# A change to a kernel

A Trainium2 kernel in Tile. Each change is traced through the code before it is run; then its result is given, and at the end why.

## The inputs

From the reference program:

~~~python
D_MODEL = 2048
BATCH = 1
SEQ = 512
DEPTH = 1
CHUNK = 64
EPS = 1e-6
MIX_WIDTH = D_MODEL
SSD_HEAD_DIM = 64
SSD_INNER = MIX_WIDTH // 2
SSD_HEADS = SSD_INNER // SSD_HEAD_DIM
SSD_GROUPS = 2
SSD_STATE = 128
SSD_CONV = 4
SSD_CONV_DIM = SSD_INNER + 2 * SSD_GROUPS * SSD_STATE
FOX_HEAD_DIM = 64
FOX_INNER = MIX_WIDTH - SSD_INNER
FOX_HEADS = FOX_INNER // FOX_HEAD_DIM
Q_BLOCK = 128
PEER_HEADS = 8
PEER_N_KEYS = 128
PEER_N_EXPERTS = PEER_N_KEYS * PEER_N_KEYS
PEER_KEY_DIM = 256
PEER_TOPK = 16
PEER_TOKEN_BLOCK = 128
IN_SPLITS = (SSD_INNER, SSD_CONV_DIM, SSD_HEADS, FOX_INNER, FOX_INNER, FOX_INNER, FOX_HEADS)
IN_PROJ_DIM = sum(IN_SPLITS)
kernel_name = "hymba_ssd_fox_peer_block"
_drawn_inputs = setup_inputs
def setup_inputs(seed: int = 0) -> dict:
    key = jax.random.key(seed)
    ks = jax.random.split(key, 20)
    f32 = jnp.float32
    nrm = lambda k, shape: jax.random.normal(k, shape, f32)
    dt0 = jnp.exp(jax.random.uniform(ks[5], (SSD_HEADS,), f32, np.log(1e-3), np.log(1e-1)))
    return {
        "x": nrm(ks[0], (BATCH, SEQ, D_MODEL)),
        "ln1_w": 1.0 + 0.02 * nrm(ks[1], (D_MODEL,)),
        "w_in": nrm(ks[2], (D_MODEL, IN_PROJ_DIM)) * D_MODEL ** -0.5,
        "conv_w": nrm(ks[3], (SSD_CONV, SSD_CONV_DIM)) * SSD_CONV ** -0.5,
        "conv_b": 0.02 * nrm(ks[4], (SSD_CONV_DIM,)),
        "dt_bias": dt0 + jnp.log(-jnp.expm1(-dt0)),
        "a_log": jnp.log(jax.random.uniform(ks[6], (SSD_HEADS,), f32, 1.0, 16.0)),
        "d_skip": 1.0 + 0.1 * nrm(ks[7], (SSD_HEADS,)),
        "ssd_norm_w": 1.0 + 0.02 * nrm(ks[8], (SSD_INNER,)),
        "fox_f_bias": jnp.linspace(1.0, 6.0, FOX_HEADS, dtype=f32) + 0.1 * nrm(ks[9], (FOX_HEADS,)),
        "w_out": nrm(ks[10], (MIX_WIDTH, D_MODEL)) * MIX_WIDTH ** -0.5,
        "ln2_w": 1.0 + 0.02 * nrm(ks[11], (D_MODEL,)),
        "peer_wq": nrm(ks[12], (D_MODEL, PEER_HEADS * PEER_KEY_DIM)) * D_MODEL ** -0.5,
        "peer_k1": nrm(ks[13], (PEER_HEADS, PEER_N_KEYS, PEER_KEY_DIM // 2)) * (PEER_KEY_DIM // 2) ** -0.5,
        "peer_k2": nrm(ks[14], (PEER_HEADS, PEER_N_KEYS, PEER_KEY_DIM // 2)) * (PEER_KEY_DIM // 2) ** -0.5,
        "peer_u": nrm(ks[15], (PEER_N_EXPERTS, D_MODEL)) * D_MODEL ** -0.5,
        "peer_v": nrm(ks[16], (PEER_N_EXPERTS, D_MODEL)) * PEER_HEADS ** -0.5,
        "lnf_w": 1.0 + 0.02 * nrm(ks[17], (D_MODEL,)),
    }
def setup_inputs(seed=0):
    import zlib
    import numpy as np
    out = dict(_drawn_inputs(seed))
    spreads = {}
    factors = {'ssd_norm_w': 8.366, 'lnf_w': 22.492, 'ln2_w': 14.494}
    for name, (base, spread) in spreads.items():
        noise = np.random.default_rng([zlib.crc32(name.encode()), seed]).standard_normal(out[name].shape)
        drawn = base * np.exp(spread * noise) if base else spread * noise
        out[name] = __import__('jax').numpy.asarray(drawn.astype(out[name].dtype))
    for name, factor in factors.items():
        out[name] = (out[name] * factor).astype(out[name].dtype)
    return out
~~~

## The kernel

This version passes the check below. Parts that the changes do not touch are left out, as marked.

~~~python
from contextlib import ExitStack
import numpy as np
import concourse.bass as bass
import concourse.tile as tile
from concourse import mybir
from concourse.masks import make_identity
F32 = mybir.dt.float32
F32R = mybir.dt.float32r
BF16 = mybir.dt.bfloat16
U32 = mybir.dt.uint32
AF = mybir.ActivationFunctionType
OP = mybir.AluOpType
AX = mybir.AxisListType
PSUM = bass.MemoryType.PSUM
DRAM = bass.MemoryType.DRAM
P = 128
T = 512
NT = 4
D = 2048
KC = 16
EPS = 1e-6
H = 16
HD = 64
PH = 8
TOPK = 16
NE = 16384
DT = 3
DN = DT * P
GB = 4
TG = 32
NTG = DN // TG
NEG = -3.0e38
LATE = 11
G_FIRST = 0.6
G_LAST = 0.6
LAG = 1
SIDE0 = -20.0
SIDE = 1.6
CAND = [16, 8, 5, 4, 3, 2, 2, 2] + [1] * 8
COFF = [int(s) for s in np.cumsum([0] + CAND)]
NCAND = COFF[-1]
B_DTF, B_SSD, B_QK, NWT = 0, 1, 13, 29
def bcast(ap, offset, dims):
    return bass.AP(tensor=ap.tensor, offset=ap.offset + offset, ap=[[0, P]] + dims)
class K:
    def __init__(self, tc, io, out, stop=None, dbg=None):
        self.tc, self.nc, self.io, self.out = tc, tc.nc, io, out
        self.stop, self.dbg = stop, dbg or {}
    def pool(self, es, name, bufs=1, space=None, **kw):
        if space is not None:
            kw["space"] = space
        if space is not DRAM:
            kw["reuse_waits"] = "tile"
        return es.enter_context(self.tc.tile_pool(name=name, bufs=bufs, **kw))
    def wload(self, src, shape, eng):
        nc = self.nc
        br, bh, bl = self.w_bufs
        raw = self.wp.tile(shape, F32, name="w_raw", tag="w_raw", bufs=br)
        nc.sync.dma_start(raw, src)
        hi = self.wp.tile(shape, F32R, name="w_hi", tag="w_hi", bufs=bh)
        lo = self.wp.tile(shape, F32R, name="w_lo", tag="w_lo", bufs=bl)
        nc.scalar.activation(hi, raw, AF.Copy)
        sub = eng.tensor_sub(lo, raw, hi.bitcast(F32))
        if eng is nc.gpsimd:
            self.pace = sub.ins
        else:
            self.pace_v = sub.ins
        return hi, lo
    def wpieces(self, src, n, piece, engines=None):
        nk, w = piece
        for i, k0 in enumerate(range(0, n, nk)):
            eng = engines[i % len(engines)] if engines else self.nc.vector
            hi, lo = self.wload(src[:, k0:k0 + nk, :], [P, nk, w], eng)
            for k in range(nk):
                yield k0 + k, hi[:, k, :], lo[:, k, :]
    def project_t(self, src, Th, Tl, ps=None):
        nc = self.nc
        if ps is None:
            ps = self.pp.tile([P, T], F32, name="mm", tag="mm", bufs=4)
        for kc, wh, wl in self.wpieces(src, KC, (8, P)):
            nc.tensor.matmul(ps, wh, Th[:, kc, :], start=(kc == 0), stop=False)
            nc.tensor.matmul(ps, wh, Tl[:, kc, :], start=False, stop=False)
            nc.tensor.matmul(ps, wl, Th[:, kc, :], start=False, stop=(kc == KC - 1))
        return ps
    def project_n(self, src, Th, Tl):
        nc = self.nc
        ps = [self.pp.tile([P, 512], F32, name="mm", tag="mm", bufs=4) for _ in range(NT)]
        for kc, wh, wl in self.wpieces(src, KC, (2, 512)):
            for t in range(NT):
                s = slice(t * P, (t + 1) * P)
                nc.tensor.matmul(ps[t], Th[:, kc, s], wh, start=(kc == 0), stop=False)
                nc.tensor.matmul(ps[t], Th[:, kc, s], wl, start=False, stop=False)
                nc.tensor.matmul(ps[t], Tl[:, kc, s], wh, start=False, stop=(kc == KC - 1))
        return ps
    def rstd(self, pool, ss, n, w, tag):
        nc = self.nc
        v = pool.tile([P, w], F32, name="rs_v", tag=tag + "v", bufs=2)
        r = pool.tile([P, w], F32, name="rs_r", tag=tag + "r", bufs=2)
        q = pool.tile([P, w], F32, name="rs_q", tag=tag + "q", bufs=2)
        nc.vector.tensor_scalar(v, ss, 1.0 / n, EPS, op0=OP.mult, op1=OP.add)
        nc.gpsimd.tensor_tensor(r, v, self.mhalf[:, :w], op=OP.pow)
        nc.vector.tensor_mul(q, r, r)
        nc.vector.tensor_mul(q, q, v)
        nc.vector.tensor_scalar(q, q, -0.5, 1.5, op0=OP.mult, op1=OP.add)
        nc.vector.tensor_mul(r, r, q)
        return r
    def to_T(self, src, t, Th, Tl, k0=0, n=KC):
        nc = self.nc
        for b in range(0, n, 4):
            tp = self.pp.tile([P, 4, P], F32, name="tp", tag="tp", bufs=2)
            for j in range(4):
                nc.tensor.transpose(tp[:, j, :], src[:, (b + j) * P:(b + j + 1) * P], self.ident)
            hs = Th[:, k0 + b:k0 + b + 4, t * P:(t + 1) * P]
            nc.scalar.activation(hs, tp, AF.Copy)
            nc.vector.tensor_sub(Tl[:, k0 + b:k0 + b + 4, t * P:(t + 1) * P], tp, hs.bitcast(F32))
    def lnrow(self, w):
        r = self.bp.tile([P, D], F32, name="lnrow", tag="lnrow", bufs=1)
        self.nc.sync.dma_start(r, bcast(w, 0, [[1, D]]))
        return r
    def new_T(self):
        return (self.tpool.tile([P, KC, T], F32R, name="T_hi", tag="T_hi", bufs=1),
                self.tpool.tile([P, KC, T], F32R, name="T_lo", tag="T_lo", bufs=1))
    def build(self):
        tc, nc = self.tc, self.nc
        with ExitStack() as es:
            self.dp = self.pool(es, "dram", space=DRAM)
            self.cp = self.pool(es, "consts")
            self.pp = self.pool(es, "ps", space=PSUM)
            self.consts()
            with ExitStack() as es_mid:
                with ExitStack() as es2:
                    self.wp = self.pool(es2, "wpool")
                    self.w_bufs = (3, 3, 3)
                    self.tpool = self.pool(es2, "tpool")
                    with ExitStack() as es3:
                        self.bp = self.pool(es3, "big")
                        self.front()
                        if self.stop == "front":
                            return
                        self.mid_split()
                    self.mid_out(es_mid)
                self.t2 = self.pool(es, "t2")
                self.sx = self.pool(es, "sx")
                self.mid_norm()
            self.wp = self.pool(es, "wpool2")
            self.w_bufs = (3, 5, 5)
            with ExitStack() as es2:
                tk = self.pool(es2, "tk")
                top = self.scores(tk)
                steps = self.peer_prologue(tk, top)
            with ExitStack() as es2:
                self.peer(es2, steps)
    def dump(self, name, tile_ap):
        if name in self.dbg:
            self.nc.sync.dma_start(self.dbg[name], tile_ap)
    def consts(self):
        nc, io, cp = self.nc, self.io, self.cp
        self.ident = cp.tile([P, P], F32, name="ident")
        make_identity(nc, self.ident)
        self.identb = cp.tile([P, P], BF16, name="identb")
        nc.vector.tensor_copy(self.identb, self.ident)
        self.maskb = cp.tile([P, P], BF16, name="maskb")
# ... lines 163 to 165 left out
        self.maskT = cp.tile([P, P], F32, name="maskT")
# ... lines 167 to 169 left out
        self.iota = cp.tile([P, P], F32, name="iota")
        nc.gpsimd.iota(self.iota, pattern=[[1, P]], base=0, channel_multiplier=0,
                       allow_small_or_imprecise_dtypes=True)
        self.mhalf = cp.tile([P, 4], F32, name="mhalf")
        nc.vector.memset(self.mhalf, -0.5)
        self.convw = cp.tile([P, 12, 4], F32, name="convw")
        nc.scalar.dma_start(self.convw, io["conv_w"])
        self.convb = cp.tile([P, 12], F32, name="convb")
        nc.scalar.dma_start(self.convb, io["conv_b"])
        self.bias = cp.tile([64, 1], F32, name="bias")
# ... lines 180 to 182 left out
        self.sgn = cp.tile([64, 1], F32, name="sgn")
        nc.vector.memset(self.sgn[0:32, :], 1.0)
        nc.vector.memset(self.sgn[32:64, :], -1.0)
        self.alog = cp.tile([16, 1], F32, name="alog")
        nc.scalar.dma_start(self.alog, io["a_log"])
        self.dskip = cp.tile([P, H], F32, name="dskip")
        nc.scalar.dma_start(self.dskip, bcast(io["d_skip"], 0, [[1, H]]))
    def front(self):
        tc, nc, io = self.tc, self.nc, self.io
        Th, Tl = self.new_T()
        self.mixn = self.bp.tile([P, NT, 1024], F32, name="mixn", tag="mixn")
        self.mixf = self.bp.tile([P, 8, T], F32, name="mixf", tag="mixf")
        ln1 = self.lnrow(io["ln1_w"])
        with ExitStack() as es:
            xp = self.pool(es, "xp")
            for t in range(NT):
                xt = xp.tile([P, D], F32, name="xt", tag="xt", bufs=2)
                nc.sync.dma_start(xt, io["x"][t])
                jk = xp.tile([P, D], BF16, name="jk", tag="jk", bufs=2)
                ss = xp.tile([P, 1], F32, name="ss", tag="ss", bufs=2)
                nc.scalar.activation(jk, xt, AF.Square, accum_out=ss)
                r = self.rstd(xp, ss, D, 1, "n1")
                nc.vector.scalar_tensor_tensor(xt, xt, r, ln1, op0=OP.mult, op1=OP.mult)
                self.to_T(xt, t, Th, Tl)
            self.dtf(Th, Tl, xp)
        with ExitStack() as es:
            sp = self.pool(es, "ssd")
            for g in range(2):
                self.ssd(g, Th, Tl, sp)
        self.fox_v(Th, Tl)
        with ExitStack() as es:
            fp = self.pool(es, "fox")
            for hp in range(8):
                self.fox(hp, Th, Tl, fp)
        self.dump("mixn", self.mixn)
        self.dump("mixf", self.mixf)
    def dtf(self, Th, Tl, xp):
        nc, io, cp = self.nc, self.io, self.cp
        ps = self.project_t(io["wT"][B_DTF], Th, Tl)
        N = 64
        new = lambda n: xp.tile([N, T], F32, name=n, tag=n)
        v, e, s, s2, p = new("dv"), new("de"), new("dsx"), new("ds2"), new("dp")
        nc.vector.tensor_scalar(v, ps[:N, :], self.bias, self.sgn, op0=OP.add, op1=OP.mult)
        nc.vector.scalar_tensor_tensor(e, v, -1.0, v, op0=OP.mult, op1=OP.max)
        nc.scalar.activation(e, e, AF.Exp, scale=-1.0)
        nc.vector.tensor_scalar(s, e, 2.0, None, op0=OP.add)
        nc.vector.reciprocal(s, s)
        nc.vector.tensor_mul(s, s, e)
        nc.vector.tensor_mul(s2, s, s)
        nc.vector.tensor_scalar(p, s2, 1.0 / 19, None, op0=OP.mult)
        for c in (17, 15, 13, 11, 9, 7, 5, 3):
            nc.vector.scalar_tensor_tensor(p, p, 1.0 / c, s2, op0=OP.add, op1=OP.mult)
        nc.vector.scalar_tensor_tensor(p, p, 1.0, s, op0=OP.add, op1=OP.mult)
        nc.vector.tensor_scalar(p, p, 2.0, None, op0=OP.mult)
        sp = xp.tile([N, T], F32, name="softp")
        nc.vector.scalar_tensor_tensor(sp, v, 0.0, p, op0=OP.max, op1=OP.add)
        ab = xp.tile([N, T], F32, name="ab")
        nc.vector.memset(ab, 0.0)
        A = xp.tile([16, 1], F32, name="Aneg")
        nc.scalar.activation(A, self.alog, AF.Exp)
        nc.vector.tensor_scalar(e[0:16, :], sp[0:16, :], A, -1.0, op0=OP.mult, op1=OP.mult)
        ones = xp.tile([N, T], F32, name="ones", tag="ones")
        nc.vector.memset(ones, 1.0)
        for c in range(NT):
            s_ = slice(c * P, (c + 1) * P)
            nc.vector.tensor_tensor_scan(ab[0:16, s_], ones[0:16, s_], e[0:16, s_], 0.0,
                                         op0=OP.mult, op1=OP.add)
        nc.vector.tensor_tensor_scan(ab[32:48, :], ones[32:48, :], sp[32:48, :], 0.0,
                                     op0=OP.mult, op1=OP.subtract)
        self.rows = self.dp.tile([N, T], F32, name="rows")
        nc.scalar.dma_start(self.rows, ab)
        self.nab = cp.tile([P, NT, N], F32, name="nab")
        self.nsp = cp.tile([P, NT, N], F32, name="nsp")
        for src, dst in ((ab, self.nab), (sp, self.nsp)):
            tp = self.pp.tile([P, NT, N], F32, name="tp", tag="tp", bufs=2)
            for c in range(NT):
                nc.tensor.transpose(tp[:, c, :], src[:, c * P:(c + 1) * P], self.ident[:N, :N])
            nc.vector.tensor_copy(dst, tp)
        self.eac = cp.tile([P, NT, H], F32, name="eac")
        nc.scalar.activation(self.eac, self.nab[:, :, 0:16], AF.Exp)
        self.dump("ab", ab)
        self.dump("sp", sp)
    def conv(self, blk, ps, pool, tag):
        nc = self.nc
        acc = pool.tile([P, T], F32, name="cv_" + tag, tag="cv_" + tag, bufs=2 if tag == "x" else 1)
        w = lambda k: self.convw[:, blk, k:k + 1]
        nc.vector.tensor_scalar(acc, ps, w(3), self.convb[:, blk:blk + 1], op0=OP.mult, op1=OP.add)
        for k in range(3):
            n = 3 - k
            nc.vector.scalar_tensor_tensor(acc[:, n:], ps[:, :T - n], w(k), acc[:, n:],
                                           op0=OP.mult, op1=OP.add)
        nc.scalar.activation(acc, acc, AF.Silu)
        return acc
    def ssd(self, g, Th, Tl, sp):
        nc, io = self.nc, self.io
        wT = io["wT"]
        b0 = B_SSD + 6 * g
        R = 8
        CT = self.conv(10 + g, self.project_t(wT[b0 + 1], Th, Tl), sp, "C")
        BT = self.conv(8 + g, self.project_t(wT[b0], Th, Tl), sp, "B")
        Bn = sp.tile([P, NT, P], F32, name="Bn", tag="Bn")
        tp = self.pp.tile([P, NT, P], F32, name="tp", tag="tp", bufs=2)
# ... lines 285 to 287 left out
        xs = sp.tile([P, NT, 512], F32, name="xs", tag="xs")
        for j in range(4):
            xT = self.conv(4 * g + j, self.project_t(wT[b0 + 2 + j], Th, Tl), sp, "x")
            tp = self.pp.tile([P, NT, P], F32, name="tp", tag="tp", bufs=2)
# ... lines 292 to 298 left out
        nw = sp.tile([P, 512], F32, name="nw", tag="nw")
        nc.sync.dma_start(nw, bcast(io["ssd_norm_w"], g * 512, [[1, 512]]))
        ss = sp.tile([P, NT], F32, name="sss", tag="sss")
# ... lines 302 to 304 left out
        for c in range(NT):
            arow = sp.tile([P, R, P], F32, name="arow", tag="arow", bufs=1)
# ... lines 307 to 309 left out
            cd = sp.tile([P, R], F32, name="cd", tag="cd", bufs=2)
            dc = sp.tile([P, R], F32, name="dc", tag="dc", bufs=2)
# ... lines 312 to 317 left out
            cb = self.pp.tile([P, P], F32, name="at", tag="at", bufs=2)
            cs = slice(c * P, (c + 1) * P)
            nc.tensor.matmul(cb, BT[:, cs], CT[:, cs], start=True, stop=True)
            cbm = sp.tile([P, P], F32, name="cbm", tag="cbm", bufs=2)
            nc.vector.tensor_mul(cbm, cb, self.maskT)
            M = sp.tile([P, R, P], F32, name="M", tag="M", bufs=1)
            nc.vector.tensor_mul(M, arow, cbm[:, None, :].to_broadcast([P, R, P]))
            xdt = sp.tile([P, 512], F32, name="xdt", tag="xdt", bufs=1)
            nc.vector.tensor_mul(hv(xdt), hv(xs[:, c, :]), hb(dtn))
            yd = self.pp.tile([P, 512], F32, name="at", tag="at", bufs=2)
# ... lines 328 to 330 left out
            y = sp.tile([P, 512], F32, name="y", tag="y", bufs=2)
            nc.vector.tensor_mul(hv(y), hv(xs[:, c, :]), hb(self.dskip[:, g * R:(g + 1) * R]))
            nc.vector.tensor_add(y, y, yd)
            if c:
                yo = self.pp.tile([P, 512], F32, name="at", tag="at", bufs=2)
                nc.tensor.matmul(yo, CT[:, cs], prev, start=True, stop=True)
                tmp = sp.tile([P, 512], F32, name="yt", tag="yt", bufs=1)
                nc.vector.tensor_mul(hv(tmp), hv(yo), hb(self.eac[:, c, g * R:(g + 1) * R]))
                nc.vector.tensor_add(y, y, tmp)
            if c < NT - 1:
                nc.vector.tensor_mul(hv(xdt), hv(xdt), hb(dc))
                st = self.pp.tile([P, 512], F32, name="at", tag="at", bufs=2)
                nc.tensor.matmul(st, Bn[:, c, :], xdt, start=True, stop=True)
                new = sp.tile([P, 512], F32, name="prev", tag="prev", bufs=2)
# ... lines 345 to 356 left out
    def fox_v(self, Th, Tl):
        nc = self.nc
        self.vn = self.bp.tile([P, NT, 1024], F32, name="vn", tag="vn")
        for i in range(2):
            ps = self.project_n(self.io["wN"][2 + i], Th, Tl)
            for t in range(NT):
                nc.scalar.activation(self.vn[:, t, i * 512:(i + 1) * 512], ps[t], AF.Copy)
    def fox(self, hp, Th, Tl, fp):
        nc, io = self.nc, self.io
        q = fp.tile([P, T], F32, name="fq", tag="fq", bufs=2)
        k = fp.tile([P, T], F32, name="fk", tag="fk", bufs=2)
        nc.scalar.activation(q, self.project_t(io["wT"][B_QK + 2 * hp], Th, Tl), AF.Copy, scale=HD ** -0.5)
        nc.scalar.activation(k, self.project_t(io["wT"][B_QK + 2 * hp + 1], Th, Tl), AF.Copy)
        yT = self.pp.tile([P, T], F32, name="mm", tag="mm", bufs=4)
        for hh in range(2):
            h = 2 * hp + hh
            rs = slice(hh * HD, (hh + 1) * HD)
            crow = fp.tile([P, T], F32, name="crow", tag="crow", bufs=2)
            nc.sync.dma_start(crow, bcast(self.rows, (32 + h) * T, [[1, T]]))
            pT = fp.tile([P, NT, T], F32, name="pT", tag="pT", bufs=2)
            for t in range(NT):
                qe = (t + 1) * P
                S = self.pp.tile([P, T], F32, name="at", tag="at", bufs=2)
                ts_ = slice(t * P, qe)
                nc.tensor.matmul(S[:, :qe], q[rs, ts_], k[rs, :qe], start=True, stop=False,
                                 skip_group_check=True)
                nc.tensor.matmul(S[:, ts_], self.identb, self.maskb, start=False, stop=True,
                                 skip_group_check=True)
                pr = fp.tile([P, T], F32, name="pr", tag="pr", bufs=3)
                nc.vector.scalar_tensor_tensor(pr[:, :qe], S[:, :qe], self.nab[:, t, 32 + h:33 + h],
                                               crow[:, :qe], op0=OP.add, op1=OP.subtract)
                mx = fp.tile([P, 1], F32, name="mx", tag="mx", bufs=4)
                nc.vector.tensor_reduce(mx, pr[:, :qe], axis=AX.X, op=OP.max, negate=True)
                sm = fp.tile([P, 1], F32, name="sm", tag="sm", bufs=4)
                nc.scalar.activation(pr[:, :qe], pr[:, :qe], AF.Exp, bias=mx, accum_out=sm)
                nc.vector.reciprocal(sm, sm)
                nc.vector.tensor_scalar(pr[:, :qe], pr[:, :qe], sm, None, op0=OP.mult)
                tp = self.pp.tile([P, NT, P], F32, name="tp", tag="tp", bufs=2)
                for c in range(t + 1):
                    nc.tensor.transpose(tp[:, c, :], pr[:, c * P:(c + 1) * P], self.ident)
                nc.scalar.activation(pT[:, :t + 1, ts_], tp[:, :t + 1, :], AF.Copy)
                for c in range(t + 1):
                    nc.tensor.matmul(yT[rs, ts_], self.vn[:, c, h * HD:(h + 1) * HD], pT[:, c, ts_],
                                     start=(c == 0), stop=(c == t), skip_group_check=True)
        nc.vector.tensor_copy(self.mixf[:, hp, :], yT)
    def mid_split(self):
        nc = self.nc
        self.mixT = Th, Tl = self.new_T()
        for t in range(NT):
            self.to_T(self.mixn[:, t, :], t, Th, Tl, 0, 8)
        for c in range(8):
            nc.scalar.activation(Th[:, 8 + c, :], self.mixf[:, c, :], AF.Copy)
            nc.vector.tensor_sub(Tl[:, 8 + c, :], self.mixf[:, c, :], Th[:, 8 + c, :].bitcast(F32))
    def mid_out(self, es):
        nc, io = self.nc, self.io
        mp = self.mp = self.pool(es, "mid", side="right")
        self.ln2 = mp.tile([P, D], F32, name="ln2")
        nc.sync.dma_start(self.ln2, bcast(io["ln2_w"], 0, [[1, D]]))
        self.x1d = [self.dp.tile([P, D], F32, name=f"x1d{t}") for t in range(NT)]
        self.x1 = x1 = [mp.tile([P, D], F32, name=f"x1_{t}") for t in range(NT)]
        self.ss2 = ss = [mp.tile([P, 4], F32, name=f"ss2_{t}") for t in range(NT)]
        for dc in range(4):
            cs = slice(dc * 512, (dc + 1) * 512)
            for t in range(NT):
                nc.sync.dma_start(x1[t][:, cs], io["x"][t][:, cs])
            ps = self.project_n(io["wo"][dc], *self.mixT)
            for t in range(NT):
                nc.vector.tensor_add(x1[t][:, cs], x1[t][:, cs], ps[t])
                nc.scalar.dma_start(self.x1d[t][:, cs], x1[t][:, cs])
                jk = mp.tile([P, 512], BF16, name="jk2", tag="jk2", bufs=2)
                nc.scalar.activation(jk, x1[t][:, cs], AF.Square, accum_out=ss[t][:, dc:dc + 1])
    def mid_norm(self):
        nc, mp, x1 = self.nc, self.mp, self.x1
        self.T2 = [self.t2.tile([P, KC, DN], F32R, name=f"T2{n}") for n in "hl"]
        self.T3 = [self.sx.tile([P, KC, P], F32R, name=f"T3{n}", tag="row", bufs=2) for n in "hl"]
        self.h2n = self.sx.tile([P, D], F32, name="h2n")
        for t in range(NT):
            sm = mp.tile([P, 1], F32, name="sm2", tag="sm2", bufs=2)
            nc.vector.reduce_sum(sm, self.ss2[t], axis=AX.X)
            r = self.rstd(mp, sm, D, 1, "n2")
            o = self.h2n if t == DT else x1[t]
            nc.vector.scalar_tensor_tensor(o, x1[t], r, self.ln2, op0=OP.mult, op1=OP.mult)
            if t < DT:
                self.to_T(o, t, *self.T2)
            else:
                self.to_T(o, 0, *self.T3)
    def scores(self, tk):
        nc, io = self.nc, self.io
        kT = self.sx.tile([P, 16, P], F32, name="kT", tag="S", bufs=4)
        nc.sync.dma_start(kT, io["kT"])
        v = [tk.tile([P, PH, 2, TOPK], F32, name=f"tk_v{t}") for t in range(NT)]
        iu = [tk.tile([P, PH, 2, TOPK], U32, name=f"tk_iu{t}") for t in range(NT)]
        for c4 in range(4):
            qp = [self.pp.tile([P, DN], F32, name="mm", tag="mm", bufs=4) for _ in range(4)]
            q3 = self.pp.tile([P, 512], F32, name="at", tag="at", bufs=2)
            for kc, wh, wl in self.wpieces(io["wq"][c4], KC, (2, 512), (nc.vector, nc.gpsimd)):
                f, l = kc == 0, kc == KC - 1
                for j in range(4):
                    c = slice(j * P, (j + 1) * P)
                    nc.tensor.matmul(qp[j], wh[:, c], self.T2[0][:, kc, :], start=f, stop=False)
                    nc.tensor.matmul(qp[j], wh[:, c], self.T2[1][:, kc, :], start=False, stop=False)
                    nc.tensor.matmul(qp[j], wl[:, c], self.T2[0][:, kc, :], start=False, stop=l)
                nc.tensor.matmul(q3, self.T3[0][:, kc, :], wh, start=f, stop=False)
                nc.tensor.matmul(q3, self.T3[0][:, kc, :], wl, start=False, stop=False)
                nc.tensor.matmul(q3, self.T3[1][:, kc, :], wh, start=False, stop=l)
            qn = tk.tile([P, 512], F32, name="qn", tag="tk_oh", bufs=5)
            nc.scalar.activation(qn, q3, AF.Copy)
            tp = self.pp.tile([P, 4, P], F32, name="tp", tag="tp", bufs=2)
            for j in range(4):
                nc.tensor.transpose(tp[:, j, :], qn[:, j * P:(j + 1) * P], self.ident)
            for j in range(4):
                hh = c4 * 4 + j
                q = tk.tile([P, T], F32, name="pq", tag="tk_oh", bufs=5)
                nc.scalar.activation(q[:, :DN], qp[j], AF.Copy)
                nc.scalar.activation(q[:, DN:], tp[:, j, :], AF.Copy)
                sp = self.pp.tile([P, NT, P], F32, name="at", tag="at", bufs=2)
                for t in range(NT):
                    nc.tensor.matmul(sp[:, t, :], q[:, t * P:(t + 1) * P], kT[:, hh, :], start=True, stop=True)
                S = tk.tile([P, NT, P], F32, name="S", tag="tk_oh", bufs=5)
                nc.scalar.activation(S, sp, AF.Copy)
                for t in (3, 0, 1, 2):
                    self.top16(tk, S[:, t, :], v[t][:, hh // 2, hh % 2, :], iu[t][:, hh // 2, hh % 2, :], "mr1")
        return v, iu
    def top16(self, pool, S, v, i, tag):
        nc = self.nc
        w = S.shape[-1]
        s2 = pool.tile([P, w], F32, name="mr", tag=tag, bufs=2)
        nc.vector.max(out=v[:, 0:8], in_=S)
        nc.vector.max_index(out=i[:, 0:8], in_max=v[:, 0:8], in_values=S)
        nc.vector.match_replace(out=s2, in_to_replace=v[:, 0:8], in_values=S, imm_value=NEG)
        nc.vector.max(out=v[:, 8:16], in_=s2)
        nc.vector.max_index(out=i[:, 8:16], in_max=v[:, 8:16], in_values=s2)
    def topk(self, t, up, v, iu, res):
        nc = self.nc
        new = lambda n, shape, dt=F32, b=1: up.tile(shape, dt, name=n, tag=n, bufs=b)
# ... lines 492 to 496 left out
        for src, dst in ((v, cand), (ix, code)):
# ... lines 498 to 523 left out
        sm = new("tk_sm", [P, PH])
        nc.vector.reduce_sum(sm, g, axis=AX.X)
# ... lines 526 to 533 left out
    def gates(self, t, up, res):
        nc = self.nc
        new = lambda n, shape, dt=F32, b=1: up.tile(shape, dt, name=n, tag=n, bufs=b)
# ... lines 537 to 542 left out
        def turn():
            tp = self.pp.tile([P, 3, P], F32, name="tp", tag="tp", bufs=2)
            for j, src in enumerate((fi[:, 0, :], fi[:, 1, :], res["g"])):
                nc.tensor.transpose(tp[:, j, :], src, self.ident)
            nc.scalar.activation(tr, tp, AF.Copy)
        yield 1.0, turn
        yield None, None
        for p in range(P // TG):
            gb = [self.sx.tile([P, 64, TG], F32, name="gb", tag="S", bufs=4) for _ in range(2)]
            for k4 in range(0, TG, 4):
                A = up.tile([P, 4, P], F32, name="ga_A", tag="tk_oh", bufs=5)
                B = up.tile([P, 4, P], F32, name="ga_B", tag="tk_oh", bufs=5)
# ... lines 555 to 560 left out
                def mm(A=A, B=B, k4=k4, gb=gb, p=p):
                    tag = "at" if k4 % 8 else "tp"
                    ps = self.pp.tile([P, 4, P], F32, name=tag, tag=tag, bufs=2)
                    for k in range(4):
                        nc.tensor.matmul(ps[:, k, :], B[:, k, :], A[:, k, :], start=True, stop=True)
                    for i in range(2):
                        nc.scalar.activation(gb[i][:, :, k4:k4 + 4],
                                             ps[:, :, i * 64:(i + 1) * 64].rearrange("p k n -> p n k"), AF.Copy)
                    if k4 + 4 == TG:
                        for i in range(2):
                            nc.scalar.dma_start(self.Gd[:, t * (P // TG) + p, i * 64:(i + 1) * 64, :], gb[i])
                yield 1.6, mm
    def gather(self):
        nc, io = self.nc, self.io
        act = self.cp.tile([P, P], F32, name="act")
        def rows(src, j):
            row = self.sx.tile([P, D], F32, name="row", tag="row", bufs=2)
            with self.tc.issue_after(self.pace):
                nc.gpsimd.indirect_dma_start(out=row, out_offset=None, in_=src,
                                             in_offset=bass.IndirectOffsetOnAxis(ap=self.idx3[:, j:j + 1], axis=0))
            return row
        def dot(row, j):
            nc.vector.scalar_tensor_tensor(row, row, 1.0, self.h2n, op0=OP.mult, op1=OP.mult,
                                           accum_out=act[:, j:j + 1])
        def add(row, j):
            nc.vector.scalar_tensor_tensor(self.x2[DT], row, act[:, j:j + 1], self.x2[DT],
                                           op0=OP.mult, op1=OP.add)
        for src, use in ((io["u"], dot), (io["v"], add)):
# ... lines 589 to 599 left out
    def peer_init(self):
        self.NG = P // GB
        self.Gd = self.dp.tile([P, NTG, P, TG], F32, name="Gd")
        self.Ad = {}
        self.idx3 = self.cp.tile([P, P], U32, name="idx3")
        self.g3 = self.cp.tile([P, P], F32, name="g3")
        self.ga = None
        self.left = 2 * P
        self.todo = LATE * GB * (G_FIRST + G_LAST) + (self.NG - LATE) * GB * 2
        self.owed = 0.0
    def tick(self, share=1.0):
        self.todo -= share
        if self.ga is None:
            return
        self.owed += share * self.left / max(self.todo - 2, 1)
        while self.owed >= 1 and self.left:
            self.owed -= 1
            self.left -= 1
            next(self.ga, None)
    def up(self, gi, engines, side=None):
        nc = self.nc
        Th, Tl = self.T2
        A = self.sx.tile([P, GB, DN], F32, name="A", tag="A", bufs=2)
        for i in range(GB):
            ps = self.pp.tile([P, DN], F32, name="at", tag="at", bufs=2) if side is None else \
                self.pp.tile([P, DN], F32, name="mm", tag="mm", bufs=4)
# ... lines 626 to 634 left out
    def peer_prologue(self, tk, top):
# ... lines 636 to 657 left out
        m, state, later = main(), {"due": SIDE0, "on": True}, []
        def side():
            for w in later[:]:
                w[0] -= 1
# ... lines 662 to 674 left out
        with self.tc.manual_schedule(engines={nc.tensor.engine}):
            while state["on"]:
                A = self.up(gi, (nc.gpsimd,), side)
                self.Ad[gi] = self.dp.tile([P, GB, DN], F32, name=f"Ad{gi}")
# ... lines 679 to 681 left out
    def down(self, gi, A, fu, share=1.0):
        nc, io = self.nc, self.io
        G = fu.tile([P, NTG, GB, TG], F32, name="G", tag="G", bufs=1)
# ... lines 685 to 687 left out
        Wh = fu.tile([P, GB, DN], F32R, name="Wh", tag="Wh", bufs=2)
        Wl = fu.tile([P, GB, DN], F32R, name="Wl", tag="Wl", bufs=2)
        nc.scalar.activation(Wh, A, AF.Copy)
        nc.vector.tensor_sub(Wl, A, Wh.bitcast(F32))
        rows = io["v"][gi * GB * P:(gi + 1) * GB * P, :].rearrange("(b p) d -> p b d", p=P)
        for dc in range(4):
# ... lines 694 to 696 left out
            for t in range(DT):
                ps = self.pp.tile([P, 512], F32, name="mm", tag="mm", bufs=4)
# ... lines 699 to 706 left out
    def peer(self, es, first):
        nc, io = self.nc, self.io
        fu = self.pool(es, "fu")
        self.x2 = [self.sx.tile([P, D], F32, name="x2", tag="S", bufs=4) for _ in range(NT)]
        for t in range(NT):
            nc.scalar.dma_start(self.x2[t], self.x1d[t])
        before = None
        for gi in range(first, self.NG):
            A = self.up(gi, (nc.vector, nc.gpsimd))
# ... lines 716 to 718 left out
        for gi in range(first):
            A = self.sx.tile([P, GB, DN], F32, name="A", tag="A", bufs=2)
# ... lines 721 to 726 left out
        lnf = self.sx.tile([P, D], F32, name="lnf", tag="row", bufs=2)
        nc.scalar.dma_start(lnf, bcast(io["lnf_w"], 0, [[1, D]]))
        for t in (DT,) + tuple(range(DT)):
            x2 = self.x2[t]
            sm = fu.tile([P, 1], F32, name="sm3", tag="sm3", bufs=2)
            jk = self.sx.tile([P, D], BF16, name="jk3", tag="row", bufs=2)
# ... lines 733 to 736 left out
def build(tc, io, out, stop=None, dbg=None):
    K(tc, io, out, stop, dbg).build()
def layout(a):
# ... lines 740 to 750 left out
    t3 = lambda m: m.reshape(KC, P, -1).transpose(1, 0, 2)
# ... lines 752 to 755 left out
    out["wo"] = np.stack([t3(f["w_out"][:, i * 512:(i + 1) * 512]) for i in range(4)])
# ... lines 757 to 770 left out
def kernel(**inputs):
# ... lines 772 to 774 left out
    arrays, io = {}, {}
    for name, a in layout(inputs).items():
        arrays[f"in_{name}_dram"] = a
        io[name] = nc.dram_tensor(f"in_{name}_dram", a.shape, mybir.dt.from_np(a.dtype),
                                  kind="ExternalInput").ap()
    out = nc.dram_tensor("out_0_dram", (NT, P, D), F32, kind="ExternalOutput").ap()
# ... lines 781 to 785 left out
~~~

## The check

Each version is built for the chip and then run in the instruction-level simulator with its race detector on. The run must end, and the outputs must be finite and agree with the reference within bounds. A version can fail by a data race, a semaphore race, a deadlock, NaN or inf, wrong values, a read of memory that it has not written, or a refusal by the build. The simulator fills memory that was never written with NaN and refuses most reads of bytes that still belong to an earlier tile. Tile gives a tile its slot at its first write; tiles of one tag take their slots in the order in which the code first writes them, while other ready work may be reordered; a deadlock over slots is found when the kernel is built. The race detector takes semaphore waits and drains, with what follows from them, as order. Queue order serves between TensorE's matmuls and transposes, except in the row-tile case below; on another engine it does not order a compute instruction's write after an earlier compute instruction's read, whatever the distance. It also counts as data races, when nothing orders them, two engines on one PSUM bank and 32-partition quadrant, reads included; two matmuls from different row tiles of one tiling mode into one bank and quadrant; and two Pool instructions in which different Q7 cores both read or both write the same 16 partitions, the cores being counted from each operand's start partition. A wait on an engine's compute instruction covers its earlier compute instructions. Most reads of SBUF or PSUM bytes last written under another tensor's name are refused, padding included.

## Change 1, to the kernel above

~~~diff
--- before.py
+++ after.py
@@ -73,16 +73,17 @@
             hi, lo = self.wload(src[:, k0:k0 + nk, :], [P, nk, w], eng)
             for k in range(nk):
                 yield k0 + k, hi[:, k, :], lo[:, k, :]
-    def project_t(self, src, Th, Tl, ps=None):
-        nc = self.nc
-        if ps is None:
-            ps = self.pp.tile([P, T], F32, name="mm", tag="mm", bufs=4)
+    def project_t(self, src, Th, Tl, slot=None):
+        nc = self.nc
+        ps = self.pp.tile([P, T], F32, name="mm", tag="mm", bufs=4)
         for kc, wh, wl in self.wpieces(src, KC, (8, P)):
             nc.tensor.matmul(ps, wh, Th[:, kc, :], start=(kc == 0), stop=False)
             nc.tensor.matmul(ps, wh, Tl[:, kc, :], start=False, stop=False)
             nc.tensor.matmul(ps, wl, Th[:, kc, :], start=False, stop=(kc == KC - 1))
+            if slot and kc % 4 == 3:
+                slot()
         return ps
-    def project_n(self, src, Th, Tl):
+    def project_n(self, src, Th, Tl, slot=None):
         nc = self.nc
         ps = [self.pp.tile([P, 512], F32, name="mm", tag="mm", bufs=4) for _ in range(NT)]
         for kc, wh, wl in self.wpieces(src, KC, (2, 512)):
@@ -91,6 +92,8 @@
                 nc.tensor.matmul(ps[t], Th[:, kc, s], wh, start=(kc == 0), stop=False)
                 nc.tensor.matmul(ps[t], Th[:, kc, s], wl, start=False, stop=False)
                 nc.tensor.matmul(ps[t], Tl[:, kc, s], wh, start=False, stop=(kc == KC - 1))
+            if slot:
+                slot(kc)
         return ps
     def rstd(self, pool, ss, n, w, tag):
         nc = self.nc
@@ -134,12 +137,9 @@
                     self.tpool = self.pool(es2, "tpool")
                     with ExitStack() as es3:
                         self.bp = self.pool(es3, "big")
-                        self.front()
-                        if self.stop == "front":
-                            return
-                        self.mid_split()
-                    self.mid_out(es_mid)
-                self.t2 = self.pool(es, "t2")
+                        with ExitStack() as es_fox:
+                            self.front(es_fox)
+                            self.mid(es_mid, es)
                 self.sx = self.pool(es, "sx")
                 self.mid_norm()
             self.wp = self.pool(es, "wpool2")
@@ -187,33 +187,42 @@
         nc.scalar.dma_start(self.alog, io["a_log"])
         self.dskip = cp.tile([P, H], F32, name="dskip")
         nc.scalar.dma_start(self.dskip, bcast(io["d_skip"], 0, [[1, H]]))
-    def front(self):
+    def front(self, es_fox):
         tc, nc, io = self.tc, self.nc, self.io
         Th, Tl = self.new_T()
         self.mixn = self.bp.tile([P, NT, 1024], F32, name="mixn", tag="mixn")
         self.mixf = self.bp.tile([P, 8, T], F32, name="mixf", tag="mixf")
-        ln1 = self.lnrow(io["ln1_w"])
         with ExitStack() as es:
             xp = self.pool(es, "xp")
             for t in range(NT):
-                xt = xp.tile([P, D], F32, name="xt", tag="xt", bufs=2)
-                nc.sync.dma_start(xt, io["x"][t])
-                jk = xp.tile([P, D], BF16, name="jk", tag="jk", bufs=2)
-                ss = xp.tile([P, 1], F32, name="ss", tag="ss", bufs=2)
-                nc.scalar.activation(jk, xt, AF.Square, accum_out=ss)
-                r = self.rstd(xp, ss, D, 1, "n1")
-                nc.vector.scalar_tensor_tensor(xt, xt, r, ln1, op0=OP.mult, op1=OP.mult)
-                self.to_T(xt, t, Th, Tl)
+                xt = xp.tile([P, D], F32, name="xt", tag="xt", bufs=3)
+                jk = xp.tile([P, 512], BF16, name="jk", tag="jk", bufs=2)
+                ss = xp.tile([P, 5], F32, name="ss", tag="ss", bufs=2)
+                for c in range(4):
+                    cs = slice(c * 512, (c + 1) * 512)
+                    nc.sync.dma_start(xt[:, cs], io["x"][t][:, cs])
+                    nc.scalar.activation(jk, xt[:, cs], AF.Square, accum_out=ss[:, c:c + 1])
+                if t == 0:
+                    ln1 = self.lnrow(io["ln1_w"])
+                nc.vector.reduce_sum(ss[:, 4:5], ss[:, 0:4], axis=AX.X)
+                r = self.rstd(xp, ss[:, 4:5], D, 1, "n1")
+                for c in range(4):
+                    cs = slice(c * 512, (c + 1) * 512)
+                    nc.vector.scalar_tensor_tensor(xt[:, cs], xt[:, cs], r, ln1[:, cs], op0=OP.mult, op1=OP.mult)
+                    self.to_T(xt[:, cs], t, Th, Tl, 4 * c, 4)
             self.dtf(Th, Tl, xp)
         with ExitStack() as es:
             sp = self.pool(es, "ssd")
             for g in range(2):
                 self.ssd(g, Th, Tl, sp)
         self.fox_v(Th, Tl)
-        with ExitStack() as es:
-            fp = self.pool(es, "fox")
-            for hp in range(8):
-                self.fox(hp, Th, Tl, fp)
+        fp = self.pool(es_fox, "fox")
+        self.fox_steps = self.fox(fp)
+        qk = self.fox_qk(0, Th, Tl, fp, None)
+        for hp in range(8):
+            self.fox_in = (hp,) + qk
+            if hp < 7:
+                qk = self.fox_qk(hp + 1, Th, Tl, fp, lambda: next(self.fox_steps, None))
         self.dump("mixn", self.mixn)
         self.dump("mixf", self.mixf)
     def dtf(self, Th, Tl, xp):
@@ -361,85 +370,121 @@
             ps = self.project_n(self.io["wN"][2 + i], Th, Tl)
             for t in range(NT):
                 nc.scalar.activation(self.vn[:, t, i * 512:(i + 1) * 512], ps[t], AF.Copy)
-    def fox(self, hp, Th, Tl, fp):
+    def fox_qk(self, hp, Th, Tl, fp, slot):
         nc, io = self.nc, self.io
         q = fp.tile([P, T], F32, name="fq", tag="fq", bufs=2)
         k = fp.tile([P, T], F32, name="fk", tag="fk", bufs=2)
-        nc.scalar.activation(q, self.project_t(io["wT"][B_QK + 2 * hp], Th, Tl), AF.Copy, scale=HD ** -0.5)
-        nc.scalar.activation(k, self.project_t(io["wT"][B_QK + 2 * hp + 1], Th, Tl), AF.Copy)
-        yT = self.pp.tile([P, T], F32, name="mm", tag="mm", bufs=4)
-        for hh in range(2):
+        nc.scalar.activation(q, self.project_t(io["wT"][B_QK + 2 * hp], Th, Tl, slot), AF.Copy, scale=HD ** -0.5)
+        nc.scalar.activation(k, self.project_t(io["wT"][B_QK + 2 * hp + 1], Th, Tl, slot), AF.Copy)
+        return q, k
+    def fox(self, fp):
+        nc = self.nc
+        waiting = []
+        def unit(hp, q, k, hh, t, crow, yT):
             h = 2 * hp + hh
             rs = slice(hh * HD, (hh + 1) * HD)
-            crow = fp.tile([P, T], F32, name="crow", tag="crow", bufs=2)
-            nc.sync.dma_start(crow, bcast(self.rows, (32 + h) * T, [[1, T]]))
-            pT = fp.tile([P, NT, T], F32, name="pT", tag="pT", bufs=2)
-            for t in range(NT):
-                qe = (t + 1) * P
-                S = self.pp.tile([P, T], F32, name="at", tag="at", bufs=2)
-                ts_ = slice(t * P, qe)
-                nc.tensor.matmul(S[:, :qe], q[rs, ts_], k[rs, :qe], start=True, stop=False,
-                                 skip_group_check=True)
-                nc.tensor.matmul(S[:, ts_], self.identb, self.maskb, start=False, stop=True,
-                                 skip_group_check=True)
-                pr = fp.tile([P, T], F32, name="pr", tag="pr", bufs=3)
-                nc.vector.scalar_tensor_tensor(pr[:, :qe], S[:, :qe], self.nab[:, t, 32 + h:33 + h],
-                                               crow[:, :qe], op0=OP.add, op1=OP.subtract)
-                mx = fp.tile([P, 1], F32, name="mx", tag="mx", bufs=4)
-                nc.vector.tensor_reduce(mx, pr[:, :qe], axis=AX.X, op=OP.max, negate=True)
-                sm = fp.tile([P, 1], F32, name="sm", tag="sm", bufs=4)
-                nc.scalar.activation(pr[:, :qe], pr[:, :qe], AF.Exp, bias=mx, accum_out=sm)
-                nc.vector.reciprocal(sm, sm)
-                nc.vector.tensor_scalar(pr[:, :qe], pr[:, :qe], sm, None, op0=OP.mult)
-                tp = self.pp.tile([P, NT, P], F32, name="tp", tag="tp", bufs=2)
-                for c in range(t + 1):
-                    nc.tensor.transpose(tp[:, c, :], pr[:, c * P:(c + 1) * P], self.ident)
-                nc.scalar.activation(pT[:, :t + 1, ts_], tp[:, :t + 1, :], AF.Copy)
-                for c in range(t + 1):
-                    nc.tensor.matmul(yT[rs, ts_], self.vn[:, c, h * HD:(h + 1) * HD], pT[:, c, ts_],
-                                     start=(c == 0), stop=(c == t), skip_group_check=True)
-        nc.vector.tensor_copy(self.mixf[:, hp, :], yT)
-    def mid_split(self):
-        nc = self.nc
-        self.mixT = Th, Tl = self.new_T()
-        for t in range(NT):
-            self.to_T(self.mixn[:, t, :], t, Th, Tl, 0, 8)
-        for c in range(8):
-            nc.scalar.activation(Th[:, 8 + c, :], self.mixf[:, c, :], AF.Copy)
-            nc.vector.tensor_sub(Tl[:, 8 + c, :], self.mixf[:, c, :], Th[:, 8 + c, :].bitcast(F32))
-    def mid_out(self, es):
+            qe = (t + 1) * P
+            ts_ = slice(t * P, qe)
+            S = self.pp.tile([P, T], F32, name="at", tag="at", bufs=2)
+            nc.tensor.matmul(S[:, :qe], q[rs, ts_], k[rs, :qe], start=True, stop=False, skip_group_check=True)
+            nc.tensor.matmul(S[:, ts_], self.identb, self.maskb, start=False, stop=True, skip_group_check=True)
+            pr = fp.tile([P, T], F32, name="pr", tag="pr", bufs=4)
+            nc.vector.scalar_tensor_tensor(pr[:, :qe], S[:, :qe], self.nab[:, t, 32 + h:33 + h],
+                                           crow[:, :qe], op0=OP.add, op1=OP.subtract)
+            mx = fp.tile([P, 1], F32, name="mx", tag="mx", bufs=4)
+            nc.vector.tensor_reduce(mx, pr[:, :qe], axis=AX.X, op=OP.max, negate=True)
+            sm = fp.tile([P, 1], F32, name="sm", tag="sm", bufs=4)
+            nc.scalar.activation(pr[:, :qe], pr[:, :qe], AF.Exp, bias=mx, accum_out=sm)
+            nc.vector.reciprocal(sm, sm)
+            nc.vector.tensor_scalar(pr[:, :qe], pr[:, :qe], sm, None, op0=OP.mult)
+            yield
+            yield
+            tp = self.pp.tile([P, NT, P], F32, name="tp", tag="tp", bufs=2)
+            for c in range(t + 1):
+                nc.tensor.transpose(tp[:, c, :], pr[:, c * P:(c + 1) * P], self.ident)
+            pT = fp.tile([P, NT, P], F32, name="pT", tag="pT", bufs=3)
+            nc.scalar.activation(pT[:, :t + 1, :], tp[:, :t + 1, :], AF.Copy)
+            yield
+            for c in range(t + 1):
+                nc.tensor.matmul(yT[rs, ts_], self.vn[:, c, h * HD:(h + 1) * HD], pT[:, c, :],
+                                 start=(c == 0), stop=(c == t), skip_group_check=True)
+            if hh == 1 and t == NT - 1:
+                nc.vector.tensor_copy(self.mixf[:, hp, :], yT)
+        def advance():
+            for u in waiting[:]:
+                if next(u, 0) == 0:
+                    waiting.remove(u)
+        while True:
+            hp, q, k = self.fox_in
+            yT = self.pp.tile([P, T], F32, name="mm", tag="mm", bufs=4)
+            for hh in range(2):
+                crow = fp.tile([P, T], F32, name="crow", tag="crow", bufs=2)
+                nc.sync.dma_start(crow, bcast(self.rows, (32 + 2 * hp + hh) * T, [[1, T]]))
+                for t in range(NT):
+                    advance()
+                    waiting.append(unit(hp, q, k, hh, t, crow, yT))
+                    next(waiting[-1])
+                    yield
+            if hp == 7:
+                break
+        while waiting:
+            advance()
+            yield
+    def mid(self, es, es_t2):
         nc, io = self.nc, self.io
+        Th, Tl = self.new_T()
+        def split(slot, c):
+            nc.scalar.activation(Th[:, slot, :], self.mixf[:, c, :], AF.Copy)
+            nc.vector.tensor_sub(Tl[:, slot, :], self.mixf[:, c, :], Th[:, slot, :].bitcast(F32))
+        for c in range(7):
+            split(c, c)
+        def slot(kc):
+            if kc < 4:
+                for t in (2 * (kc % 2), 2 * (kc % 2) + 1):
+                    self.to_T(self.mixn[:, t, (kc // 2) * 512:(kc // 2 + 1) * 512], t, Th, Tl, 7 + 4 * (kc // 2), 4)
+            if next(self.fox_steps, 0) == 0 and not done:
+                done.append(1)
+                split(15, 7)
+        done = []
+        self.t2 = self.pool(es_t2, "t2", side="right")
         mp = self.mp = self.pool(es, "mid", side="right")
-        self.ln2 = mp.tile([P, D], F32, name="ln2")
-        nc.sync.dma_start(self.ln2, bcast(io["ln2_w"], 0, [[1, D]]))
+        ln2 = mp.tile([P, D], F32, name="ln2")
+        nc.sync.dma_start(ln2, bcast(io["ln2_w"], 0, [[1, D]]))
         self.x1d = [self.dp.tile([P, D], F32, name=f"x1d{t}") for t in range(NT)]
         self.x1 = x1 = [mp.tile([P, D], F32, name=f"x1_{t}") for t in range(NT)]
-        self.ss2 = ss = [mp.tile([P, 4], F32, name=f"ss2_{t}") for t in range(NT)]
+        self.ss2 = ss = mp.tile([P, NT, 4], F32, name="ss2")
         for dc in range(4):
             cs = slice(dc * 512, (dc + 1) * 512)
             for t in range(NT):
                 nc.sync.dma_start(x1[t][:, cs], io["x"][t][:, cs])
-            ps = self.project_n(io["wo"][dc], *self.mixT)
+            ps = self.project_n(io["wo"][dc], Th, Tl, slot if dc == 0 else None)
             for t in range(NT):
                 nc.vector.tensor_add(x1[t][:, cs], x1[t][:, cs], ps[t])
                 nc.scalar.dma_start(self.x1d[t][:, cs], x1[t][:, cs])
                 jk = mp.tile([P, 512], BF16, name="jk2", tag="jk2", bufs=2)
-                nc.scalar.activation(jk, x1[t][:, cs], AF.Square, accum_out=ss[t][:, dc:dc + 1])
+                nc.scalar.activation(jk, x1[t][:, cs], AF.Square, accum_out=ss[:, t, dc:dc + 1])
+                eng = nc.gpsimd if dc < 3 else nc.vector
+                eng.tensor_mul(x1[t][:, cs], x1[t][:, cs], ln2[:, cs])
     def mid_norm(self):
         nc, mp, x1 = self.nc, self.mp, self.x1
         self.T2 = [self.t2.tile([P, KC, DN], F32R, name=f"T2{n}") for n in "hl"]
         self.T3 = [self.sx.tile([P, KC, P], F32R, name=f"T3{n}", tag="row", bufs=2) for n in "hl"]
         self.h2n = self.sx.tile([P, D], F32, name="h2n")
+        sm = mp.tile([P, NT], F32, name="sm2")
+        nc.vector.reduce_sum(sm, self.ss2, axis=AX.X)
+        r = self.rstd(mp, sm, D, NT, "n2")
         for t in range(NT):
-            sm = mp.tile([P, 1], F32, name="sm2", tag="sm2", bufs=2)
-            nc.vector.reduce_sum(sm, self.ss2[t], axis=AX.X)
-            r = self.rstd(mp, sm, D, 1, "n2")
             o = self.h2n if t == DT else x1[t]
-            nc.vector.scalar_tensor_tensor(o, x1[t], r, self.ln2, op0=OP.mult, op1=OP.mult)
-            if t < DT:
-                self.to_T(o, t, *self.T2)
-            else:
-                self.to_T(o, 0, *self.T3)
+            for c in range(4):
+                cs = slice(c * 512, (c + 1) * 512)
+                if c < 2:
+                    nc.scalar.activation(o[:, cs], x1[t][:, cs], AF.Copy, scale=r[:, t:t + 1])
+                else:
+                    nc.vector.tensor_scalar(o[:, cs], x1[t][:, cs], r[:, t:t + 1], None, op0=OP.mult)
+                if t < DT:
+                    self.to_T(o[:, cs], t, *self.T2, 4 * c, 4)
+                else:
+                    self.to_T(o[:, cs], 0, *self.T3, 4 * c, 4)
     def scores(self, tk):
         nc, io = self.nc, self.io
         kT = self.sx.tile([P, 16, P], F32, name="kT", tag="S", bufs=4)
@@ -753,7 +798,8 @@
     out["wT"] = np.stack([t3(c) for c in cols])
     nat = [w[:, s:s + 512] for s in (0, 512, 4624, 5136)]
     out["wN"] = np.stack([t3(c) for c in nat])
-    out["wo"] = np.stack([t3(f["w_out"][:, i * 512:(i + 1) * 512]) for i in range(4)])
+    order = [8, 9, 10, 11, 12, 13, 14, 0, 1, 2, 3, 4, 5, 6, 7, 15]
+    out["wo"] = np.stack([t3(f["w_out"][:, i * 512:(i + 1) * 512])[:, order, :] for i in range(4)])
     out["wq"] = np.stack([t3(f["peer_wq"][:, i * 512:(i + 1) * 512]) for i in range(4)])
     out["x"] = f["x"].reshape(NT, P, D)
     out["conv_w"] = f["conv_w"].reshape(4, 12, P).transpose(2, 1, 0)
~~~

### Trace

1. Hunks in order.
- `project_t`, `project_n`: gain a `slot` callback, called after kc 3, 7, 11, 15 in `project_t` and after every kc in `project_n`. `project_t` loses its `ps` argument. Tag `mm`, 4 PSUM slots.
- `build`: `front(es_fox)` and `mid(es_mid, es)` now both run inside pools `wpool`, `tpool` and `big`, and `mid` inside `fox` too. Pool `t2` moves into `mid`, on the right side.
- `front`: `xt` bufs 3, `jk` [P,512], `ss` [P,5], work split in four column pieces. Fox attention becomes the generator `fox_steps`.
- `fox_qk`, `fox`: q and k are separated from attention. Units run in four stages, `pr` bufs 4, `pT` [P,4,128] bufs 3.
- `mid`: replaces `mid_split` and `mid_out`. It makes a new T pair and splits `mixf` chunks, with fox steps run inside the dc = 0 projection. x1 is multiplied by ln2 early.
- `mid_norm`: one `rstd` of width 4, scale on ScalarE or VectorE.
- `layout`: rows of `w_out` are permuted by `order`.

2. Callbacks in `front`. A `project_t` calls `slot` 4 times and `fox_qk` calls it 8 times. One pair in `fox` yields 2 × 4 = 8 times. First trip: `fox_in` is (0, q, k) before the first `next`, and `fox_qk(1)` consumes pair 0. Middle trip: `fox_qk(4)` consumes pair 3. Last: `fox_qk(7)` consumes pair 6, then `fox_in` becomes pair 7 and no step follows in `front`. The pairing of data is right.

3. Front norm. The `ss[:, 0:4]` columns are written by four `accum_out` operands, then `reduce_sum` writes column 4. `ln1` is loaded at t = 0 before its first reader. `self.to_T(xt[:, cs], t, Th, Tl, 4 * c, 4)` runs b = 0 only, reads local columns 0..511 and writes chunks 4c..4c+3. Values match the old loop. The pool `xp` holds xt 24576, jk 2048, eight [64,512] fp32 tiles of 16384, and small tiles, about 43 KB in all. This closes.

4. Weight order. Slots 0..6 hold fox chunks 0..6, which face rows 8..14. For kc = 0..3, `to_T` fills slots 7..10 for t 0,1 then 2,3, then slots 11..14, facing rows 0..7. Slot 15 faces 15. These are all emitted before kc = 7, the first reader. The permutation is consistent.

5. Is `mixf[:, 6, :]` written before `split(6, 6)`? A unit created at step s stops at its first yield. Step s+1 reaches the second yield, s+2 makes `pT`, and s+3 issues the yT matmuls and, for the last unit, `nc.vector.tensor_copy(self.mixf[:, hp, :], yT)`. The last unit of pair 6 is created at the eighth step of `fox_qk(7)`, so its copy is emitted at the third step of pair 7, in `slot(2)` of `mid`. `for c in range(7): split(c, c)` is emitted earlier. The split reads 2048 bytes per partition that no instruction has written under the name `mixf`. Dependencies follow code order, so the later copy only waits for this read. This is a fault.

6. Do the PSUM slots suffice in `mid`? Tags `mm` 4, `tp` 2 and `at` 2 fill the 8 banks that the Trainium skill's PSUM page gives. `project_n` first writes four `mm` tiles at kc = 0. Pair 7's `yT` is also `mm`, and its first matmul is emitted at kc = 3. It needs one of the four slots after `ps[0..3]` have taken theirs. Those are released only after `nc.vector.tensor_add(x1[t][:, cs], x1[t][:, cs], ps[t])`, which follows the kc = 15 matmul.

7. Does kc = 15 depend on that `yT`? Pair 7 yields at kc 0..7, the drain yields at kc 8, 9, 10, and at kc = 11 the generator ends and `next(self.fox_steps, 0) == 0` emits `split(15, 7)`. It reads `mixf[:, 7]`, which comes from `yT`, and writes `Th[:, 15]`, read by kc = 15. So `yT` waits for a `ps` slot and every `ps` waits for `yT`. No reordering of ready work opens it. This is a cycle.

8. Does SBUF hold all the pools now open together? Bytes per partition:
- `wpool`: [P,8,128] and [P,2,512] fp32 are 4096 each, times 9: 36864.
- `tpool`: 2 × 32768 = 65536.
- `big`: mixn 16384, mixf 16384, lnrow 8192, vn 16384: 57344.
- `fox`: fq 4096, fk 4096, crow 4096, pr 8192, pT 6144: 26624, plus mx and sm.
- `mid`: ln2 8192, x1 32768, jk2 2048: 43008, plus small tiles.

The sum is 229376 without `consts` and without `t2`. The constants add several KB more: nab and nsp alone are 2048, and ident, maskT and iota 1536.

9. The limit. The Trainium skill's SBUF page gives 224 KiB active and about 208 KiB usable after descriptor scratch, which is 212992 bytes. The sum is 16384 over before `consts`; with `consts` it passes even 229376, the full active size. `t2` adds 2 × 16 × 384 × 4 = 49152, giving at least 278528.

10. Could lifetimes save the sum? Step 8 adds whole pools. `self.mid(es_mid, es)` is called before `es_fox` and `es3` close, so fox and big remain open while `mid` and its x1 tiles are created and written. The old code closed `big` (and fox before it) before `mid_out`, leaving 36864 + 65536 + 43008 = 145408. Dropping lnrow as dead still leaves 221184, above 212992. Opening on the right side adds no bytes. The old ssd phase needed 36864 + 65536 + 57344 plus the ssd pool of about 41 KB, which lay just under the limit, so the counting method agrees with the passing code.

11. Remaining places. In `mid`, gpsimd `tensor_mul` has SBUF operands only, which is legal. `x1d` is stored before the ln2 multiply, so the residual is right, and the square also comes first. `rstd` width 4 fits `mhalf` [P,4]. Scale `r[:, t:t + 1]` is a [P,1] fp32 operand. `self.T2` and `self.T3` are fully written for c 0..3. No fault here.

12. Weighing. Three faults stand: the SBUF total, the cycle over `mm`, and the early read of `mixf[:, 6]`. The early read would show only in the simulator. The total and the cycle both belong to the build. The pools must be placed in SBUF before any schedule can be complete, so the shortage is expected first, as a refusal for space. The slot deadlock is the next candidate, should the builder place tiles more loosely than whole pools. A pass is very unlikely.

Verdict before the run: the build refuses it (chance of passing: 2 in 100).

### Result

The version was refused by the build.

~~~text
ValueError: Not enough space for pool "t2" with 48 kb per partition, max_allocated=0 in MemoryType.SB. There was 19.40625 kb per partition left
  Pool allocated at kernel.py:54
  line 828, in kernel: build(tc, io, out)
  line 783, in build: K(tc, io, out, stop, dbg).build()
  line 128, in build: with ExitStack() as es:
~~~

## Trying a fix

Steps 8 to 10 found it: "t2" asks 48 kb while "wpool", "tpool", "big" and "fox" stay open, so 19.40625 kb is left. Steps 5 and 7 hold too. Running only the dc = 0 projection before those pools close, and evacuating each unit's product, cures all three.

~~~diff
--- before.py
+++ after.py
@@ -140,5 +140,6 @@
                         with ExitStack() as es_fox:
                             self.front(es_fox)
-                            self.mid(es_mid, es)
+                            ps = self.mid_first()
+                    self.mid(es_mid, es, ps)
                 self.sx = self.pool(es, "sx")
                 self.mid_norm()
@@ -381,5 +382,5 @@
         nc = self.nc
         waiting = []
-        def unit(hp, q, k, hh, t, crow, yT):
+        def unit(hp, q, k, hh, t, crow):
             h = 2 * hp + hh
             rs = slice(hh * HD, (hh + 1) * HD)
@@ -406,9 +407,9 @@
             nc.scalar.activation(pT[:, :t + 1, :], tp[:, :t + 1, :], AF.Copy)
             yield
+            y = self.pp.tile([P, P], F32, name="at", tag="at", bufs=2)
             for c in range(t + 1):
-                nc.tensor.matmul(yT[rs, ts_], self.vn[:, c, h * HD:(h + 1) * HD], pT[:, c, :],
+                nc.tensor.matmul(y[rs, :], self.vn[:, c, h * HD:(h + 1) * HD], pT[:, c, :],
                                  start=(c == 0), stop=(c == t), skip_group_check=True)
-            if hh == 1 and t == NT - 1:
-                nc.vector.tensor_copy(self.mixf[:, hp, :], yT)
+            nc.vector.tensor_copy(self.mixf[rs, hp, ts_], y[rs, :])
         def advance():
             for u in waiting[:]:
@@ -417,5 +418,4 @@
         while True:
             hp, q, k = self.fox_in
-            yT = self.pp.tile([P, T], F32, name="mm", tag="mm", bufs=4)
             for hh in range(2):
                 crow = fp.tile([P, T], F32, name="crow", tag="crow", bufs=2)
@@ -423,5 +423,5 @@
                 for t in range(NT):
                     advance()
-                    waiting.append(unit(hp, q, k, hh, t, crow, yT))
+                    waiting.append(unit(hp, q, k, hh, t, crow))
                     next(waiting[-1])
                     yield
@@ -431,5 +431,5 @@
             advance()
             yield
-    def mid(self, es, es_t2):
+    def mid_first(self):
         nc, io = self.nc, self.io
         Th, Tl = self.new_T()
@@ -437,5 +437,5 @@
             nc.scalar.activation(Th[:, slot, :], self.mixf[:, c, :], AF.Copy)
             nc.vector.tensor_sub(Tl[:, slot, :], self.mixf[:, c, :], Th[:, slot, :].bitcast(F32))
-        for c in range(7):
+        for c in range(6):
             split(c, c)
         def slot(kc):
@@ -446,5 +446,11 @@
                 done.append(1)
                 split(15, 7)
+            if kc == 2:
+                split(6, 6)
         done = []
+        self.mixT = Th, Tl
+        return self.project_n(io["wo"][0], Th, Tl, slot)
+    def mid(self, es, es_t2, ps):
+        nc, io = self.nc, self.io
         self.t2 = self.pool(es_t2, "t2", side="right")
         mp = self.mp = self.pool(es, "mid", side="right")
@@ -458,5 +464,6 @@
             for t in range(NT):
                 nc.sync.dma_start(x1[t][:, cs], io["x"][t][:, cs])
-            ps = self.project_n(io["wo"][dc], Th, Tl, slot if dc == 0 else None)
+            if dc:
+                ps = self.project_n(io["wo"][dc], *self.mixT)
             for t in range(NT):
                 nc.vector.tensor_add(x1[t][:, cs], x1[t][:, cs], ps[t])
~~~

After "big" and "fox" close, 100 KiB of "wpool" and "tpool", 48 of "t2", about 42 of "mid" and under 7 of constants fit in 208. Attention products hold an "at" slot only until their own copy, so they wait for no "mm" slot. `split(6, 6)` follows the last pair 6 copy and precedes kc 6. The remaining risk is the ScalarE copy with a pointer scale, and code that the refusal kept from running. Chance of passing: 82 in 100.

The patched version passed the check.

The run confirms that the pools fit and that the patched version passes, in the simulator and not on a chip. The patch cures the space fault. Of the four pools that the try names, only "big" and "fox" close before `mid`; "wpool" and "tpool" stay open through the projections for dc = 1 to 3. The early read is mended by the move of `split(6, 6)`, which the try's list of cures leaves out. The patch also mends the early read and the `mm` cycle of steps 5 and 7, but no run tested those hunks alone. It gives up part of the overlap: the dc = 0 loads of x1 now follow the first projection in code order. Each pair takes eight small copies into `mixf` instead of one.

## Why change 1 failed

The deciding rule is that pools open together must fit together in the usable SBUF of each partition. It comes from the build's refusal, with the limit from the Trainium skill's SBUF page. `mid` is not part of the refused sum, since its pool is opened after `t2`.

Before the change, `mid_out` ran after `es3` had closed, and `t2` was opened only after `es2` had closed as well. No large pool of the front phase was then open beside it.

On a chip. The build refuses this version, so no program exists and nothing reaches a chip.

The trace in hindsight. The sum of steps 8 to 10 decided it. Its 229376 bytes include 43008 of `mid`, while the refusal falls on `t2` over 186368 bytes plus constants and small tiles; either sum is too large once `t2` is added.

Step 4 has one false detail: "These are all emitted before kc = 7" does not hold for slot 15, which step 7 rightly puts at kc = 11, still before its reader at kc = 15.

The result settles that space is refused first. The `mm` cycle of steps 6 and 7 and the early read of step 5 were never reached by a run. In the patched version `split(6, 6)` follows the generator step at kc = 2, where step 5 places the copy, and the attention product no longer takes an `mm` slot.

To carry over. When a change moves a phase inside the `with` blocks of earlier pools to overlap them, add up every pool open at each new pool's creation against the usable SBUF per partition, before studying the order of instructions.
